# A change to a kernel

A Trainium2 kernel in Tile. Each change is traced through the code before it is run; then its result is given, and at the end why.

## The inputs

From the reference program:

~~~python
D_MODEL = 1024
BATCH = 1
SEQ = 256
DEPTH = 2
HEAD_DIM = 64
ATTN_HEADS = 8
ATTN_WIDTH = ATTN_HEADS * HEAD_DIM
GLA_HEADS = 4
GLA_DK = 64
GLA_DV = 128
GLA_K_WIDTH = GLA_HEADS * GLA_DK
GLA_V_WIDTH = GLA_HEADS * GLA_DV
GLA_GATE_RANK = 16
GLA_TAU = 16.0
GLA_CHUNK = 64
MIX_WIDTH = ATTN_WIDTH + GLA_V_WIDTH
IN_WIDTH = 3 * ATTN_WIDTH + 2 * GLA_K_WIDTH + 2 * GLA_V_WIDTH + GLA_GATE_RANK
D_FF = -(-8 * D_MODEL // (3 * 256)) * 256
ROPE_THETA = 500000.0
ROPE_DIM = HEAD_DIM // 4
DILATED_PATTERNS = ((128, 1), (512, 4), (2048, 16))
N_PATTERNS = len(DILATED_PATTERNS)
N_KEYS = DILATED_PATTERNS[0][0] // DILATED_PATTERNS[0][1] + 1
Q_BLOCK = 128
RMS_EPS = 1e-6
F32 = jnp.float32
DEPTH_2 = 1
N_HEADS_FOX = 8
N_HEADS_MOBA = 8
FOX_WIDTH = N_HEADS_FOX * HEAD_DIM
MOBA_WIDTH = N_HEADS_MOBA * HEAD_DIM
MIX_WIDTH_2 = FOX_WIDTH + MOBA_WIDTH
IN_WIDTH_2 = 3 * FOX_WIDTH + 3 * MOBA_WIDTH + N_HEADS_FOX
MOBA_BLOCK = 256
MOBA_TOPK = 3
MOBA_Q_CHUNK = 64
TOP_K = 4
def setup_inputs(seed=0):
    out = dict(first_inputs(seed))
    for name, value in second_inputs(seed + 1).items():
        if name != "x":
            out[name + "_2"] = value
    return out
def setup_inputs(seed=0):
    import zlib
    import numpy as np
    out = dict(_drawn_inputs(seed))
    spreads = {}
    factors = {'b_ada_2': 4.525,
     'g_pre_mix_2': 6.004,
     'g_post_mix_2': 5.861,
     'b_forget_2': 8.0,
     'rel_bias_2': 3.91,
     'g_pre_ffn_2': 2.726,
     'g_post_ffn_2': 8.0,
     'b_router_2': 6.478,
     'b_gate_up_2': 8.0,
     'b_down_2': 52.876}
    for name, (base, spread) in spreads.items():
        noise = np.random.default_rng([zlib.crc32(name.encode()), seed]).standard_normal(out[name].shape)
        drawn = base * np.exp(spread * noise) if base else spread * noise
        out[name] = jnp.asarray(drawn.astype(out[name].dtype))
    for name, factor in factors.items():
        out[name] = (out[name] * factor).astype(out[name].dtype)
    return out
~~~

## The kernel

This version passes the check below. Parts that the changes do not touch are left out, as marked.

~~~python
import math
from contextlib import ExitStack
import numpy as np
import concourse.bass as bass
import concourse.tile as tile
from concourse import mybir
F32 = mybir.dt.float32
BF16 = mybir.dt.bfloat16
F32R = mybir.dt.float32r
I32 = mybir.dt.int32
U32 = mybir.dt.uint32
AF = mybir.ActivationFunctionType
ALU = mybir.AluOpType
AX = mybir.AxisListType
PSUM = bass.MemoryType.PSUM
DRAM = bass.MemoryType.DRAM
P = 128
T = 256
D = 1024
KC = D // P
DFF = 2816
NF = DFF // P
NE = 32
NEG = -1e30
# ... lines 25 to 31 stand in the diff
NCST = C_CAU + T
C_IOTA = P
def constants():
    c = np.zeros((P, NCST), np.float32)
    p = np.arange(P)
    half = 8
    inv = (np.float32(500000.0) ** (-(np.arange(half, dtype=np.float32) * np.float32(2.0)) / np.float32(16))).astype(np.float32)
    for t in range(2):
        ang = (p + P * t).astype(np.float32)[:, None] * inv[None, :]
        c[:, C_ROPE + 16 * t: C_ROPE + 16 * t + 8] = np.cos(ang)
        c[:, C_ROPE + 16 * t + 8: C_ROPE + 16 * t + 16] = np.sin(ang)
    dist = P + p[:, None] - np.arange(T)[None, :]
    mult = ((dist >= 0) & (dist <= 128)).astype(np.int64)
    mult += (dist >= 0) & (dist % 4 == 0)
    mult += (dist >= 0) & (dist % 16 == 0)
    c[:, C_DIL:C_DIL + T] = np.where(mult > 0, np.log(np.maximum(mult, 1)), NEG)
    c[:, C_CAU:C_CAU + T] = np.where(dist >= 0, 0.0, NEG)
    u = p[:, None]
    t = p[None, :]
    msk = np.zeros((P, P + 7 * 64), np.float32)
    msk[p, p] = 1
    lev = np.zeros((P, 9 * P), np.float32)
    lev[:, :P] = u > t
    lev[:, 8 * P:] = u <= t
    for i, n in enumerate(LEVELS):
        base = t // n * n
        mid = base + n // 2
        right = (t >= mid) & (u >= mid) & (u <= t)
        left = (t < mid) & (u > t) & (u < mid)
        lev[:, (1 + i) * P:(2 + i) * P] = right | left
        same = (u // n) == (t // n)
        right = (t % n >= n // 2)[0]
# ... lines 64 to 70 stand in the diff
    bucket = np.where(d < 16, d, np.minimum(large, 31))
    oh = np.zeros((P, 384), np.float32)
    for j in range(384):
        if j <= 255:
            oh[bucket[255 - j], j] = 1.0
        else:
            oh[32, j] = NEG
    return {"idio": idio, "lev": lev, "msk": msk, "cst": c, "oh": oh, "tri": (p[:, None] < p[None, :]).astype(np.float32)}
def kernel_body(ctx, tc, I, out, stop=None, dbg=None):
    nc = tc.nc
    V, S, G, TE = nc.vector, nc.scalar, nc.gpsimd, nc.tensor
    cpool = ctx.enter_context(tc.tile_pool(name="cpool", bufs=1))
    xpool = ctx.enter_context(tc.tile_pool(name="xpool", bufs=1))
    spool = ctx.enter_context(tc.tile_pool(name="spool", bufs=4))
    ring = ctx.enter_context(tc.tile_pool(name="ring", bufs=4))
    psum = ctx.enter_context(tc.tile_pool(name="psum", bufs=8, space=PSUM))
    dram = ctx.enter_context(tc.tile_pool(name="dram", bufs=1, space=DRAM))
    uid = [0]
    def nm(s):
        uid[0] += 1
        return f"{s}_{uid[0]}"
    def ps():
        return psum.tile([P, 512], F32, tag="ps", name=nm("ps"))
    def wtile():
        return ring.tile([P, 2048], F32, tag="w", name=nm("w"))
    def small(n, tag, dtype=F32, bufs=4):
        return spool.tile([P, n], dtype, tag=tag, name=nm(tag), bufs=bufs)
    h = cpool.tile([P, 2, D], F32, name="h")
    for t in range(2):
        nc.sync.dma_start(h[:, t, :], I["x"][t * P:(t + 1) * P, :])
    idio = cpool.tile([P, 2 * P], F32, name="idio")
    nc.scalar.dma_start(idio, I["idio"])
    ident = idio[:, :P]
    mhalf = cpool.tile([P, 4], F32, name="mhalf")
    G.memset(mhalf, -0.5)
    gate = cpool.tile([P, 2, NE], F32, name="gate")
    posm = cpool.tile([P, 2, NE], F32, name="posm")
# ... lines 108 to 113 stand in the diff
        r = small(4, "rstd")
        if second is not None:
            G.tensor_tensor(out=r[:, :n], in0=ss, in1=second, op=ALU.add)
            ss = r[:, :n]
        G.tensor_scalar(out=r[:, :n], in0=ss, scalar1=1.0 / width, scalar2=EPS, op0=ALU.mult, op1=ALU.add)
        G.tensor_tensor(out=r[:, :n], in0=r[:, :n], in1=mhalf[:, :n], op=ALU.pow)
        return r
    def square_sum(src, dst):
        S.activation(jpool.tile([P, 512], BF16, tag="junk", name=nm("junk"))[:, :src.shape[1]], src, AF.Square, accum_out=dst)
    def row_sums(halves):
        ss = small(2, "ss")
        for i, a in enumerate(halves):
            square_sum(a, ss[:, i:i + 1])
        return ss
    def gain(row, queue=nc.scalar):
        g = npool.tile([P, D], F32, tag="gain", name=nm("gain"), bufs=3)
        queue.dma_start(g, row.partition_broadcast(P))
        return g
    def halves(a):
        return [a[:, i * 512:(i + 1) * 512] for i in range(2)]
    def normed(t, gn, dst=None, shift=None, early=False):
        xn = dst if dst is not None else npool.tile([P, D], F32, tag="xn", name=nm("xn"), bufs=3)
        early = early or shift is not None
        if early:
            for a, b, g in zip(halves(xn), halves(h[:, t, :]), halves(gn)):
                V.tensor_tensor(out=a, in0=b, in1=g, op=ALU.mult)
        ss = row_sums(halves(h[:, t, :]))
        r = rstd_from(ss[:, 0:1], D, ss[:, 1:2])
        for i, a in enumerate(halves(xn)):
            if shift is not None:
                V.scalar_tensor_tensor(a, a, r[:, 0:1], halves(shift)[i], ALU.mult, ALU.add)
            elif early:
                S.activation(a, a, AF.Copy, scale=r[:, 0:1])
            else:
                V.scalar_tensor_tensor(a, halves(h[:, t, :])[i], r[:, 0:1], halves(gn)[i], ALU.mult, ALU.mult)
        return xn
    class Split:
        def __init__(self, hi, lo):
            self.hi, self.lo = hi, lo
        def h(self, kc, tok=slice(0, T)):
            return self.hi[kc // 4][:, kc % 4, tok]
        def l(self, kc, tok=slice(0, T)):
            return self.lo[kc // 4][:, kc % 4, tok]
        def fill(self, src, groups, tok):
            for i, g in enumerate(groups):
                q = ps()
                for j in range(4):
                    TE.transpose(q[:, j * P:(j + 1) * P], src[:, (4 * i + j) * P:(4 * i + j + 1) * P], ident)
                qv = q.rearrange("p (a b) -> p a b", a=4)
                hv = self.hi[g][:, :, tok]
                S.copy(hv, qv)
# ... lines 165 to 167 left out
    def toks(t):
        return slice(t * P, (t + 1) * P)
    def post_norm(t, banks, gp):
        ss = row_sums(banks)
        mg = npool.tile([P, D], F32, tag="xn", name=nm("mg"), bufs=3)
        for a, b, g in zip(halves(mg), banks, halves(gp)):
            V.tensor_tensor(out=a, in0=b, in1=g, op=ALU.mult)
        r = rstd_from(ss[:, 0:1], D, ss[:, 1:2])
        for a, b in zip(halves(h[:, t, :]), halves(mg)):
            V.scalar_tensor_tensor(a, b, r[:, 0:1], a, ALU.mult, ALU.add)
    class Piece:
        def __init__(self, raw, store=None):
            self.raw, self.store, self.w = raw, store, None
        def split(self):
            if self.w is None:
# ... lines 183 to 191 left out
                S.copy(hv, self.raw)
# ... lines 193 to 195 left out
    def mm3(o, ah, al, bh, bl, first, last):
        TE.matmul(o, lhsT=ah, rhs=bh, start=first, stop=False)
        TE.matmul(o, lhsT=al, rhs=bh, start=False, stop=False)
        TE.matmul(o, lhsT=ah, rhs=bl, start=False, stop=last)
# ... lines 200 to 203 left out
    def load_feat(w, c0):
        r = wtile()
        v = r.rearrange("p (k f) -> p k f", k=KC)
        nc.sync.dma_start(v, w[:, c0:c0 + 256].rearrange("(k p) f -> p k f", p=P))
        return [Piece(v[:, :, :P]), Piece(v[:, :, P:])]
    def load_pad(w, c0, n):
        v = wtile()[:, :KC * P].rearrange("p (k f) -> p k f", k=KC)
        G.memset(v, 0.0)
        nc.scalar.dma_start(v[:, :, :n], w[:, c0:c0 + n].rearrange("(k p) f -> p k f", p=P))
        return Piece(v)
    def mm_tok(o, x, piece, k0, nk, ks, t):
        wh, wl = piece.split()
        for k in range(2):
            kc = k0 + k
            sl = slice(k * 512, (k + 1) * 512)
            mm3(o, x.h(kc, toks(t)), x.l(kc, toks(t)), wh[:, sl], wl[:, sl], kc == ks[0], kc == ks[1])
    def mm_feat(o, x, piece):
        wh, wl = piece.split()
        for kc in range(KC):
            sl = slice(kc * P, (kc + 1) * P)
            mm3(o, wh[:, sl], wl[:, sl], x.h(kc), x.l(kc), kc == 0, kc == KC - 1)
    def side(todo, n=1):
        for _ in range(n):
            if todo:
                todo.pop(0)()
    def gemm_tok(w, c0, x, todo):
        o = [ps(), ps()]
        for i, p in enumerate(load_tok(w, c0, 0) + load_tok(w, c0, 4)):
            for t in range(2):
                mm_tok(o[t], x, p, 2 * i, KC, (0, KC - 1), t)
            side(todo)
        return o
    class First:
# ... lines 237 to 243 left out
        def run(self, x, stores, late, done):
            for p, st in zip(self.pieces[1], stores):
                p.store = st
            then = None
            for t in range(2):
                o = [ps(), ps()]
                for b, pieces in zip(o, self.pieces):
                    for i, p in enumerate(pieces):
                        mm_tok(b, x, p, 2 * i, KC, (0, KC - 1), t)
                    if then is not None:
                        then()
                        then = None
                if t == 0:
                    late()
                then = done(t, *o)
            return then
    def gemm_feat(w, c0, x, evac, todo):
        for i in range(2):
            for j, p in enumerate(load_feat(w, c0 + 256 * i)):
                o = ps()[:, :T]
# ... lines 264 to 266 left out
    class Out:
        def __init__(self, w):
            self.w = w
            self.banks = None
        def load(self, g):
            return [(half, 4 * g + 2 * i, p) for half in range(2) for i, p in enumerate(load_tok(self.w, half * 512, 4 * g))]
        def front(self, x, todo):
            self.banks = [[ps(), ps()] for _ in range(2)]
            for half, k0, p in self.load(0):
                for t in range(2):
                    mm_tok(self.banks[t][half], x, p, k0, KC, (0, KC - 1), t)
                side(todo)
            self.back = self.load(1)
        def rear(self, x, t, ready=None):
            for i, (half, k0, p) in enumerate(self.back):
                mm_tok(self.banks[t][half], x, p, k0, KC, (0, KC - 1), t)
                if i == 1 and ready is not None:
                    ready()
    def attention(qT, kbd, v1, bias, dst):
        sa, sb, sc = [], [], []
        for u in range(4):
# ... lines 288 to 290 left out
            def scores(t=t, h0=h0, nk=nk, st=st):
                s = st["s"] = mix.tile([P, 4, T], F32, tag="s", name=nm("s"), bufs=2)
# ... lines 293 to 304 left out
            def transposes(t=t, st=st):
                s = st["s"]
                pT = st["pT"] = mix.tile([P, 2, 4, P], F32, tag="pT", name=nm("pT"), bufs=2)
# ... lines 308 to 343 left out
        V.tensor_tensor(out=a, in0=v, in1=cs[:, 0:8].unsqueeze(1).unsqueeze(1).to_broadcast(ab), op=ALU.mult)
        V.tensor_tensor(out=b, in0=v, in1=cs[:, 8:16].unsqueeze(1).unsqueeze(1).to_broadcast(ab), op=ALU.mult)
        V.tensor_tensor(out=v[:, :, 0, :], in0=a[:, :, 0, :], in1=b[:, :, 1, :], op=ALU.subtract)
        V.tensor_tensor(out=v[:, :, 1, :], in0=a[:, :, 1, :], in1=b[:, :, 0, :], op=ALU.add)
    def log_sigmoid(dst, z, shape, post):
        e = mix.tile(shape, F32, tag="pT", name=nm("lse"), bufs=2)
        V.scalar_tensor_tensor(e, z, -1.0, z, ALU.mult, ALU.min)
        S.activation(e, e, AF.Exp)
        S.activation(e, e, AF.Ln, bias=1.0)
# ... lines 353 to 355 left out
    def ada_step():
        g, kc = divmod(ada["at"], KC)
# ... lines 358 to 369 left out
        V.tensor_tensor(out=m, in0=m, in1=q, op=ALU.add)
# ... lines 371 to 377 left out
    def mixer1(lay, x, start, late, done, ready, gains):
        w = I["w_in"][lay]
        todo = []
        def tile_(shape, tag, bufs=1, dtype=F32):
            return mix.tile(shape, dtype, tag=tag, name=nm(tag), bufs=bufs)
        def f32r(tag, bufs=1, n=1024):
# ... lines 384 to 387 left out
        qT = tile_([P, 4, T], "qT")
# ... lines 389 to 405 left out
        def bias(t, h0, n):
# ... lines 407 to 425 left out
            z = tile_([P, 512], "pT", 2)
# ... lines 427 to 459 left out
        X = tile_([P, 4, P], "X")
        G.memset(A, 0.0)
        kx = [None, None]
        def level(pr, t, i):
# ... lines 464 to 473 left out
            half = [P, 2, P // n, n // 2]
# ... lines 475 to 500 left out
        def att_out(t):
            ss = small(1, "ss1")
# ... lines 503 to 511 left out
        gv = tile_([P, 2, 512], "qT")
# ... lines 513 to 524 left out
        def gla_out(t):
# ... lines 526 to 531 left out
            ss = small(4, "ss4")
# ... lines 533 to 540 left out
                    part.append(tile_([P, 4, T], "pT", 2, F32R))
# ... lines 542 to 544 left out
        end = Out(I["w_out"][lay])
# ... lines 546 to 553 left out
    def ffn1(lay, x, start, late, done, ready):
# ... lines 555 to 559 left out
            return ffn.tile([P, 512], F32, tag="sg", name=nm("sg"), bufs=2)
# ... lines 561 to 565 left out
        then = start.run(x, [store] * 4, late, first)
        for b in range(2, NF // 2):
            ws = [load_feat(I[name][lay], b * 256) for name in ("w_gate", "w_up")]
            for j in range(2):
# ... lines 570 to 577 left out
                G.tensor_tensor(out=al[:, f, :], in0=a, in1=ah[:, f, :].bitcast(F32), op=ALU.subtract)
            ada_step()
            if b == 2:
                then()
        res = [[ps(), ps()], [ps(), ps()]]
        def mm_down(f, p, t, last=None):
            if last is None:
                last = f == NF - 1
            wh, wl = p.split()
            for half in range(2):
                sl = slice(half * 512, (half + 1) * 512)
                mm3(res[t][half], ah[:, f, toks(t)], al[:, f, toks(t)], wh[:, sl], wl[:, sl], f == 0, last)
        pieces = []
        for b in range(NF // 2):
            r = wtile()
            nc.sync.dma_start(r.rearrange("p (k f) -> p k f", k=2), I["w_down"][lay][b * 256:(b + 1) * 256, :].rearrange("(k p) f -> p k f", p=P))
            for k in range(2):
                f = 2 * b + k
                pieces.append(Piece(r[:, k * D:(k + 1) * D], store if NF - 8 <= f < NF - 4 else None))
# ... lines 597 to 603 left out
        done(0, res[0])()
# ... lines 605 to 609 left out
        return done(1, res[1])
    def dump(src):
        nc.sync.dma_start(dbg, src)
    with ExitStack() as cx:
        jpool = cx.enter_context(tc.tile_pool(name="jpool", bufs=1))
        npool = cx.enter_context(tc.tile_pool(name="npool", bufs=1))
        wsp = cx.enter_context(tc.tile_pool(name="wsp", bufs=4))
        def xT():
            return Split(two(xpool.tile([P, KC, T], F32R, tag="xh", name=nm("xh"))), two(xpool.tile([P, KC, T], F32R, tag="xl", name=nm("xl"))))
        gpre = gain(I["mix_pre_norm"][0], nc.sync)
        cst = npool.tile([P, NCST], F32, name="cst")
        msk = npool.tile([P, P + 7 * 64], mybir.dt.uint8, name="msk")
        wlev = npool.tile([P, 9 * P], F32R, name="wlev")
        cond = npool.tile([P, KC], F32, name="cond")
        def early():
            r = wtile()
            nc.scalar.dma_start(r[:, :9 * P], I["lev"])
            S.copy(wlev, r[:, :9 * P])
            rb = mix.tile([P, 8], F32, tag="kx", name="rb", bufs=2)
            G.memset(rb, 1.0)
            nc.gpsimd.dma_start(rb[0:NE, :], I["rel_bias"])
            oh = mix.tile([P, 384], F32, tag="X", name="oh")
            nc.gpsimd.dma_start(oh, I["oh"])
            q = ps()
            TE.matmul(q[0:8, :384], lhsT=rb, rhs=oh, start=True, stop=True)
            rv = mix.tile([8, 384], F32, tag="gkT", name="rv")
# ... lines 636 to 638 left out
        def finish(gpost, gpre, shift, nxt):
            def done(t, banks):
                post_norm(t, banks, gpost())
                xn = normed(t, gpre(), shift=shift() if shift else None)
                return lambda: nxt.fill(xn, (0, 1), toks(t))
            return done
# ... lines 645 to 650 left out
        x.fill(normed(0, gpre, early=True), (0, 1), toks(0))
# ... lines 652 to 655 left out
        late = lambda: x.fill(xn1, (0, 1), toks(1))
        for lay in range(2):
            g = {}
            def late_mix(late=late, lay=lay, g=g):
                late()
                g["mix"] = gain(I["gmix"][lay])
# ... lines 662 to 664 left out
            done = finish(lambda g=g: g["post"], lambda g=g: g["pre"], None, nxt)
            with tc.tile_pool(name="mix", bufs=1, side="right", reuse_waits="tile") as mix:
                late = mixer1(lay, x, starts[2 * lay], late_mix, done, starts[2 * lay + 1].ready, lambda g=g: g["mix"])
                if stop == f"mix{lay}":
# ... lines 669 to 671 left out
            def late_ffn(late=late, lay=lay, g=g):
# ... lines 673 to 676 left out
                else:
                    g["pre"] = gain(I["g_pre_mix"][0])
                    V.scalar_tensor_tensor(g["pre"], mod_row(1), 1.0, g["pre"], ALU.add, ALU.mult)
                    g["shift"] = mod_row(0, "gain", 3)
            nxt = xT()
            done = finish(lambda g=g: g["post"], lambda g=g: g["pre"], (lambda g=g: g["shift"]) if lay else None, nxt)
            with tc.tile_pool(name="ffn", bufs=1, side="right", reuse_waits="tile") as ffn:
                late = ffn1(lay, x, starts[2 * lay + 1], late_ffn, done, starts[2 * lay + 2].ready)
# ... lines 685 to 687 left out
        def mixer2(x, start, late, done):
            w = I["w_in_2"]
            todo = []
            def tile_(shape, tag, bufs=1, dtype=F32):
                return mix.tile(shape, dtype, tag=tag, name=nm(tag), bufs=bufs)
            def f32r(tag, bufs=1, n=1024):
                return tile_([P, n], tag, bufs, F32R)
            kbd_a, kbd_b = [tile_([P, 4, 2, T], "kbd", 2) for _ in range(2)]
            v1_a, v1_b = [tile_([P, 2, 8, 65], "v1", 2) for _ in range(2)]
            keep = [f32r("s", 2), f32r("s", 2), f32r("pT", 2), f32r("pT", 2)]
            mb = tile_([P, 8, T], "mb")
            fT, one, cum = [tile_([8, T], tag) for tag in ("fT", "one", "cum")]
            qT_a, qT_b = [tile_([P, 4, T], "qT", 2) for _ in range(2)]
            keep += [f32r("fb0"), f32r("att"), f32r("fb1", 1, 2048)]
            att_b = tile_([P, 2, 512], "att_b")
            g["router"] = mix.tile([P, KC * NE + NE + P], F32, name="rc")
            for v1, kbd in ((v1_a, kbd_a), (v1_b, kbd_b)):
                G.memset(v1[:, :, :, 64:65], 1.0)
                G.memset(kbd, 0.0)
            def first(t, a, b):
                for v1, o in ((v1_a, a), (v1_b, b)):
                    S.copy(v1[:, t, :, :64], o.rearrange("p (a d) -> p a d", a=8))
            start.run(x, [lambda: keep[0:2], lambda: keep[2:4], lambda: keep[4:6], lambda: (keep[6][:, :1024], keep[6][:, 1024:])], late, first)
            f = ps()[:, :T]
            mm_feat(f, x, load_pad(w, 3072, 8))
            bf = small(1, "bf", bufs=1)
            nc.scalar.dma_start(bf[0:8], I["b_forget"].rearrange("o h -> h o"))
            S.activation(fT, f[0:8], AF.Identity, bias=bf[0:8, 0:1])
# ... lines 716 to 719 left out
            def forget():
                log_sigmoid(fT, fT, [8, T], -1.0)
                G.memset(one, 1.0)
                V.tensor_tensor_scan(cum, one, fT, 0.0, ALU.mult, ALU.add)
                nc.scalar.dma_start(cumd, cum)
                nc.scalar.dma_start(fb1, cumd.partition_broadcast(P))
                G.tensor_tensor(out=fb0, in0=fb1[:, :, :P], in1=cst[:, C_CAU + P:C_CAU + T].unsqueeze(1).to_broadcast([P, 8, P]), op=ALU.add)
                G.tensor_tensor(out=fb1, in0=fb1, in1=cst[:, C_CAU:C_CAU + T].unsqueeze(1).to_broadcast([P, 8, T]), op=ALU.add)
            todo.append(forget)
            att = [tile_([P, 2, 512], "att"), att_b]
# ... lines 730 to 733 left out
            def evac_q(qT):
                return lambda b, o: S.activation(qT[:, b, :], o, AF.Copy, scale=0.125)
            def evac_k(kbd):
                def run(b, o):
                    for a in range(2):
                        rows = slice(64 * a, 64 * a + 64)
                        (V.tensor_copy if a else S.copy)(kbd[rows, b, a, :], o[rows])
# ... lines 741 to 745 left out
            todo += [aa[0], aa[1], lambda: (ab[0](), aa[2]()), lambda: (ac[0](), ab[1](), aa[3]()), lambda: (ac[1](), ab[2]()), lambda: (ac[2](), ab[3]()),
                     lambda: (ac[3](), ba[0]()), ba[2]]
            gemm_feat(w, 1536, x, evac_q(qT_b), todo)
            gemm_feat(w, 2048, x, evac_k(kbd_b), todo)
            side(todo, 99)
            m0 = tile_([P, 2, 4, T], "fb1", 1, F32R)
            m = Split([m0[:, 0]], [m0[:, 1]])
            for t in range(2):
                m.fill(att[0][:, t, :], (0,), toks(t))
            m.hi.append(tile_([P, 4, T], "fb0", 1, F32R))
            m.lo.append(tile_([P, 4, T], "att", 1, F32R))
            bb[0](), ba[1]()
# ... lines 758 to 772 stand in the diff
            g["post"] = gain(I["g_post_mix"][0])
            V.tensor_tensor(out=g["post"], in0=g["post"], in1=mod_row(2), op=ALU.mult)
# ... lines 775 to 780 stand in the diff
            nc.scalar.dma_start(rc[:, KC * NE + NE:], I["tri"])
        xm = xpool.tile([P, 2, D], F32, tag="xh", name="xm")
        xf = xpool.tile([P, KC, T], F32, tag="xl", name="xf")
        def done(t, banks):
            post_norm(t, banks, g["post"])
            if stop == "mix2":
                return lambda: None
            normed(t, g["pre"], dst=xm[:, t, :], shift=g["shift"])
            def rest():
                for c in range(0, KC, 4):
                    q = ps()
                    for j in range(4):
# ... lines 793 to 858 stand in the diff
        blo = mo.tile([P, 512], F32R, name="blo", bufs=1)
# ... lines 860 to 871 stand in the diff
        def etile():
            i = RING2[turn[0] % len(RING2)]
            turn[0] += 1
            if i < 0:
                return wtile()
            return (ring2 if i < 10 else ring3).tile([P, 2048], F32, tag=f"w{i}", name=nm("w2"))
        def gather(xt, pos, n):
            for kc in range(KC):
                q = ps()
                for t in range(2):
                    TE.matmul(q[:, :n], lhsT=xm[:, t, kc * P:(kc + 1) * P], rhs=pos[:, t, :], start=t == 0, stop=t == 1)
                S.copy(xt[:, kc, :], q[:, :n])
        def onehot(dst, slot0, pm, g=None):
            V.tensor_scalar(out=dst, in0=idio[:, C_IOTA + slot0:C_IOTA + slot0 + dst.shape[1]], scalar1=pm, scalar2=g, op0=ALU.is_equal,
                            op1=ALU.bypass if g is None else ALU.mult)
        class Expert:
            def __init__(self, up, down):
                self.up, self.down, self.ws, self.wd = up, down, [], []
            def load(self, n):
                for _ in range(n):
                    r = etile()
                    if len(self.ws) < KC:
# ... lines 894 to 898 left out
        def g1(banks, xt, ws, kcs):
            for kc in kcs:
                for b in range(2):
                    for a in range(2):
                        c0 = b * D + a * 512
                        TE.matmul(banks[b][64 * a:64 * a + 64, :], lhsT=xt[:, kc, :], rhs=ws[kc][:, c0:c0 + 512], start=False, stop=kc == KC - 1)
        def bias(banks, e):
            pick = mo.tile([P, 4, 64], F32R, tag="pick", name=nm("pick"), bufs=1)
            G.tensor_copy(pick, ident.rearrange("p (q e) -> p q e", q=4)[:, :, e:e + 1].to_broadcast([P, 4, 64]))
            for part in (bhi, blo):
                for b in range(2):
                    TE.matmul(banks[b], lhsT=pick[:, 2 * b:2 * b + 2, :].rearrange("p a n -> p (a n)"), rhs=part, start=part is bhi, stop=False)
        def act(a, banks, o=""):
            n = a.shape[1]
            sg = mo.tile([P, n], F32, tag=o + "sg", name=nm("sg"), bufs=1)
            ln = mo.tile([P, n], F32, tag=o + "ln", name=nm("ln"), bufs=1)
            V.tensor_scalar(out=a, in0=banks[0], scalar1=7.0, scalar2=None, op0=ALU.min)
            S.activation(sg, a, AF.Sigmoid, scale=1.702)
            V.tensor_scalar(out=ln, in0=banks[1], scalar1=7.0, scalar2=-7.0, op0=ALU.min, op1=ALU.max)
            V.tensor_tensor(out=a, in0=a, in1=sg, op=ALU.mult)
            V.scalar_tensor_tensor(a, ln, 1.0, a, ALU.add, ALU.mult)
        def g2(a, wd, y, row):
# ... lines 921 to 927 stand in the diff
                for b in range(2):
                    c0 = (f % 2) * D + b * 512
# ... lines 930 to 949 stand in the diff
                onehot(pos[:, t, :], slot0, pm(t))
            xt = mo.tile([P, KC, 32], F32, tag="oxt", name=nm("oxt"), bufs=1)
            q = ps()
            for kc in range(KC):
                for t in range(2):
                    TE.matmul(q[:, 32 * kc:32 * kc + 32], lhsT=xm[:, t, kc * P:(kc + 1) * P], rhs=pos[:, t, :], start=t == 0, stop=t == 1)
            S.copy(xt.rearrange("p k n -> p (k n)"), q[:, :KC * 32])
            return xt
        def extra_in(a, xt, sel, ws):
            banks = [ps()[:, :256] for _ in range(2)]
            for k, part in enumerate((bhi, blo)):
                for b in range(2):
                    for i in range(4):
                        TE.matmul(banks[b][32 * i:32 * i + 32, :], lhsT=sel(2 * b + i // 2).to_broadcast([P, 32]),
                                  rhs=part[:, 256 * (i % 2):256 * (i % 2) + 256].bitcast(F32), start=k == 0, stop=False)
            for kc in range(KC):
                for b in range(2):
                    for i in range(4):
                        c0 = b * D + 256 * i
                        TE.matmul(banks[b][32 * i:32 * i + 32, :], lhsT=xt[:, kc, :], rhs=ws[kc][:, c0:c0 + 256], start=False, stop=kc == KC - 1)
            act(a, banks, "o")
        def extra_out(a, slot0, pm, gt, wd):
            pg = mo.tile([P, 2, 32], F32, tag="opg", name=nm("opg"), bufs=1)
            for t in range(2):
                onehot(pg[:, t, :], slot0, pm(t), gt(t))
            q = ps()
            for j in range(2):
# ... lines 977 to 982 stand in the diff
                    c0 = (f % 2) * D + 256 * i
# ... lines 984 to 996 stand in the diff
            w = Expert(lambda kc: I["w_gate_up"][e, kc * P:(kc + 1) * P, :], lambda b: I["w_down_2"][e, b * 256:(b + 1) * 256, :])
            banks = [ps(), ps()]
            xe = xt[:, :, 96 * (e % 2):96 * (e % 2) + 96]
            w.load(AHEAD)
            bias(banks, e)
            g1(banks, xe[:, :, 0:64], w.ws, range(AHEAD))
# ... lines 1003 to 1008 stand in the diff
            rows = slice(64 * j, 64 * j + 64)
            w, banks, xe = nxt
            w.load(KC + KC // 2 - AHEAD)
            g1(banks, xe[:, :, 0:64], w.ws, range(AHEAD, KC))
            a = mo.tile([P, 512], F32, tag="g", name=nm("g"), bufs=1)
            act(a, banks)
            n = nc.values_load(cnt[0:1, e:e + 1], engines=[mybir.EngineType.PE, mybir.EngineType.Activation, mybir.EngineType.DVE],
                               min_val=0, max_val=T)
            more = [mo.tile([P, 256], F32, tag="og", name=nm("og"), bufs=2) for _ in range(2)]
            pm, gt = (lambda t: posm[:, t, e:e + 1]), (lambda t: gate[:, t, e:e + 1])
            sel = lambda q: ident[:, NE * q + e:NE * q + e + 1]
            with tc.If(n > 64):
# ... lines 1021 to 1055 stand in the diff
            with tc.For_i(0, NE, 1) as ei:
                w = Expert(lambda kc: I["w_gate_up"][bass.ds(ei, 1), kc * P:(kc + 1) * P, :].rearrange("o p f -> (o p) f"),
                           lambda b: I["w_down_2"][bass.ds(ei, 1), b * 256:(b + 1) * 256, :].rearrange("o p f -> (o p) f"))
                w.load(KC + KC // 2)
                for c in range(4):
                    a1 = mo.tile([P, 256], F32, tag="og", name=nm("og"), bufs=2)
                    extra_in(a1, extra_xt(32 * c, lambda t: now[:, t, 0:1]), lambda q: now[:, 4 + q, 0:1], w.ws)
# ... lines 1063 to 1074 stand in the diff
    return {
        "x": a["x"][0], **constants(), "c": a["c_2"][0].reshape(KC, P).T,
        "gmix": np.concatenate([a["attn_out_norm"], a["gla_out_norm"]], 1), "mix_pre_norm": a["mix_pre_norm"], "ffn_pre_norm": a["ffn_pre_norm"],
        "g_pre_mix": a["g_pre_mix_2"], "g_pre_ffn": a["g_pre_ffn_2"],
        "mix_post_norm": a["mix_post_norm"], "ffn_post_norm": a["ffn_post_norm"], "w_in": a["w_in"],
        "gla_w_gate_up": a["gla_w_gate_up"], "gla_b_gate": a["gla_b_gate"], "w_out": a["w_out"], "w_gate": a["w_gate"],
        "w_up": a["w_up"], "w_down": a["w_down"], "w_ada": a["w_ada_2"][0], "b_ada": a["b_ada_2"], "g_post_mix": a["g_post_mix_2"],
        "w_in_2": a["w_in_2"][0], "b_forget": a["b_forget_2"], "rel_bias": a["rel_bias_2"], "w_out_2": a["w_out_2"][0],
        "g_post_ffn": a["g_post_ffn_2"], "w_router": a["w_router_2"][0], "b_router": a["b_router_2"],
        "w_gate_up": a["w_gate_up_2"][0], "b_gate_up": a["b_gate_up_2"][0], "w_down_2": a["w_down_2"][0], "b_down": a["b_down_2"][0],
    }
_OUTS = [((T, D), "float32")]
def kernel(**inputs):
# ... lines 1088 to 1091 left out
    for name, a in layout(inputs).items():
        a = np.ascontiguousarray(a)
        arrays[f"in_{name}_dram"] = a
        aps[name] = nc.dram_tensor(f"in_{name}_dram", a.shape, mybir.dt.from_np(a.dtype), kind="ExternalInput").ap()
    out = nc.dram_tensor("out_0_dram", (T, D), F32, kind="ExternalOutput").ap()
# ... lines 1097 to 1100 left out
    return r.results[0]["out_0_dram"].reshape(1, T, D)
~~~

## The check

Each version is built for the chip and then run in the instruction-level simulator with its race detector on. The run must end, and the outputs must be finite and agree with the reference within bounds. A version can fail by a data race, a semaphore race, a deadlock, NaN or inf, wrong values, a read of memory that it has not written, or a refusal by the build. The simulator fills memory that was never written with NaN and refuses most reads of bytes that still belong to an earlier tile. Tile gives a tile its slot at its first write; tiles of one tag take their slots in the order in which the code first writes them, while other ready work may be reordered; a deadlock over slots is found when the kernel is built.

## Change 1, to the kernel above

~~~diff
--- before.py
+++ after.py
@@ -25,7 +25,7 @@
 EPS = 1e-6
 LEVELS = (128, 64, 32, 16, 8, 4, 2)
 AHEAD = 2
-RING2 = (-1, 0, 1, -1, 2, 3, -1, 4, 5, -1, 6, 10, 11, 7, 8, 9)
+RING2 = (-1, 0, 1, -1, 2, 3, -1, 4, 5, -1, 6, 10, 11, 12, 7, 8, 9)
 C_ROPE = 0
 C_DIL = C_ROPE + 32
 C_CAU = C_DIL + T
@@ -64,7 +64,7 @@
         msk[:, P + i * 64:P + (i + 1) * 64] = (same & (u % n < n // 2))[:, right]
     idio = np.zeros((P, 2 * P), np.float32)
     idio[p, p] = 1.0
-    idio[:, C_IOTA:] = np.arange(P)[None, :]
+    idio[:, C_IOTA:] = np.arange(1, P + 1)[None, :]
     d = np.arange(T)
     f = np.maximum(d, 1).astype(np.float32)
     large = 16 + (np.log(f / np.float32(16)) / np.float32(math.log(128 / 16)) * np.float32(16)).astype(np.int32)
@@ -108,6 +108,7 @@
     cnt = cpool.tile([P, NE + 1], I32, name="cnt")
     toep = dram.tile([P, 8, 384], F32, name="toep")
     modd = dram.tile([6, D], F32, name="modd")
+    lastd = dram.tile([1, D], F32, name="lastd")
     cumd = dram.tile([8, T], F32, name="cumd")
     def rstd_from(ss, width, second=None):
         n = ss.shape[1]
@@ -758,15 +759,14 @@
             todo += [lambda: (bc[0](), bb[2](), ba[3]()), lambda: (bc[2](), bb[1]()), lambda: (bc[1](), bb[3]()), lambda: (bc[3](), m.fill(att[1][:, 0, :], (1,), toks(0)))]
             end = Out(I["w_out_2"])
             end.front(m, todo)
-            bd = tile_([P, D], "qT", 2)
-            G.memset(bd, 0.0)
-            nc.scalar.dma_start(bd[0:NE, :], I["b_down"])
             end.rear(m, 0)
             m.fill(att[1][:, 1, :], (1,), toks(1))
             done(0, end.banks[0])()
             end.rear(m, 1)
-            done(1, end.banks[1])()
-            return bd
+            rest = done(1, end.banks[1])
+            if stop != "mix2":
+                route(0)
+            rest()
         g = {}
         def late_mix(late=late):
             late()
@@ -775,6 +775,11 @@
             g["pre"] = gain(I["g_pre_ffn"][0])
             V.scalar_tensor_tensor(g["pre"], mod_row(4), 1.0, g["pre"], ALU.add, ALU.mult)
             g["shift"] = mod_row(3, "gain", 3)
+            gf = npool.tile([P, 2 * 8], F32, tag="gf", name="gf")
+            nc.scalar.dma_start(gf[:, 0:8], I["g_post_ffn"].rearrange("o (p c) -> (o p) c", c=8))
+            nc.scalar.dma_start(gf[:, 8:16], modd[5:6].rearrange("o (p c) -> (o p) c", c=8))
+            G.tensor_tensor(out=gf[:, 0:8], in0=gf[:, 0:8], in1=gf[:, 8:16], op=ALU.mult)
+            nc.scalar.dma_start(lastd.rearrange("o (p c) -> (o p) c", c=8), gf[:, 0:8])
             rc = g["router"]
             nc.scalar.dma_start(rc[:, :KC * NE].rearrange("p (k e) -> p k e", k=KC), I["w_router"].rearrange("(k p) e -> p k e", p=P))
             nc.scalar.dma_start(rc[:, KC * NE:KC * NE + NE], I["b_router"][0].partition_broadcast(P))
@@ -793,66 +798,56 @@
                         TE.transpose(q[:, j * P:(j + 1) * P], xm[:, t, (c + j) * P:(c + j + 1) * P], ident)
                     (V.tensor_copy if c else S.copy)(xf[:, c:c + 4, toks(t)], q.rearrange("p (a b) -> p a b", a=4))
             return rest
+        iot = idio[:, C_IOTA:C_IOTA + NE]
+        def route(t):
+            if t == 0:
+                rw = g["rw"] = mix.tile([P, 512], F32, tag="att_b", name="rw")
+                G.memset(rw[:, :P], 1.0)
+            rw, rc = g["rw"], g["router"]
+            wr, br = rc[:, :KC * NE].rearrange("p (k e) -> p k e", k=KC), rc[:, KC * NE:KC * NE + NE]
+            sel, lg, ex = (rw[:, P + NE * (3 * t + i):P + NE * (3 * t + i + 1)] for i in range(3))
+            q = ps()
+            for kc in range(KC):
+                TE.matmul(q[:, :NE], lhsT=xf[:, kc, t * P:(t + 1) * P], rhs=wr[:, kc, :], start=kc == 0, stop=kc == KC - 1)
+            V.tensor_tensor(out=lg, in0=q[:, :NE], in1=br, op=ALU.add)
+            top = spool.tile([P, 8], F32, tag="top", name=nm("top"), bufs=2)
+            V.max(top, lg)
+            ntop = spool.tile([P, 1], F32, tag="ntop", name=nm("ntop"), bufs=2)
+            V.tensor_scalar_mul(ntop, top[:, 0:1], -1.0)
+            eg = spool.tile([P, 4], F32, tag="eg", name=nm("eg"), bufs=2)
+            se = spool.tile([P, 1], F32, tag="se", name=nm("se"), bufs=2)
+            S.activation(eg, top[:, 0:4], AF.Exp, bias=ntop[:, 0:1], accum_out=se)
+            S.activation(ex, lg, AF.Exp, bias=ntop[:, 0:1])
+            ix = spool.tile([P, 8], U32, tag="ix", name=nm("ix"), bufs=2)
+            V.max_index(ix, top, lg)
+            ixf = spool.tile([P, 8], F32, tag="ixf", name=nm("ixf"), bufs=2)
+            V.tensor_scalar_add(ixf, ix, 1.0)
+            V.tensor_scalar(out=sel, in0=iot, scalar1=ixf[:, 0:1], scalar2=None, op0=ALU.is_equal)
+            for j in range(1, 4):
+                V.scalar_tensor_tensor(sel, iot, ixf[:, j:j + 1], sel, ALU.is_equal, ALU.add)
+            V.reciprocal(se, se)
+            V.scalar_tensor_tensor(gate[:, t, :], ex, se[:, 0:1], sel, ALU.mult, ALU.mult)
+        def slots():
+            rw, tri = g["rw"], g["router"][:, KC * NE + NE:]
+            ones = rw[:, :P]
+            sel = [rw[:, P + 3 * NE * t:P + 3 * NE * t + NE] for t in range(2)]
+            for t in range(2):
+                q = ps()
+                TE.matmul(q[:, :NE], lhsT=tri, rhs=sel[t], start=True, stop=t == 0)
+                if t:
+                    TE.matmul(q[:, :NE], lhsT=ones, rhs=sel[0], start=False, stop=True)
+                V.scalar_tensor_tensor(posm[:, t, :], q[:, :NE], 1.0, sel[t], ALU.add, ALU.mult)
+            q = ps()
+            for t in range(2):
+                TE.matmul(q[:, :NE], lhsT=ones, rhs=sel[t], start=t == 0, stop=t == 1)
+            V.tensor_copy(cnt[:, :NE], q[:, :NE])
+            V.tensor_reduce(out=cnt[:, NE:NE + 1], in_=q[:, :NE], axis=AX.X, op=ALU.max)
         with tc.tile_pool(name="mix", bufs=1, side="right", reuse_waits="tile") as mix:
-            bd = mixer2(x, starts[4], late_mix, done)
+            mixer2(x, starts[4], late_mix, done)
             if stop == "mix2":
                 return dump(h)
-            rc = g["router"]
-            wr, br, tri = rc[:, :KC * NE].rearrange("p (k e) -> p k e", k=KC), rc[:, KC * NE:KC * NE + NE], rc[:, KC * NE + NE:]
-            rw = mix.tile([P, D], F32, tag="att_b", name="rw")
-            ones, sel = rw[:, :P], rw[:, P:P + 2 * NE].rearrange("p (t e) -> p t e", t=2)
-            gT = rw[:, 768:]
-            G.memset(ones, 1.0)
-            G.memset(gT, 0.0)
-            iot = idio[:, C_IOTA:C_IOTA + NE]
-            for t in range(2):
-                q = ps()
-                for kc in range(KC):
-                    TE.matmul(q[:, :NE], lhsT=xf[:, kc, t * P:(t + 1) * P], rhs=wr[:, kc, :], start=kc == 0, stop=kc == KC - 1)
-                lg = rw[:, 192 + NE * t:192 + NE * (t + 1)]
-                V.tensor_tensor(out=lg, in0=q[:, :NE], in1=br, op=ALU.add)
-                top = spool.tile([P, 8], F32, tag="top", name=nm("top"), bufs=2)
-                V.max(top, lg)
-                ix = spool.tile([P, 8], U32, tag="ix", name=nm("ix"), bufs=2)
-                V.max_index(ix, top, lg)
-                ixf = spool.tile([P, 8], F32, tag="ixf", name=nm("ixf"), bufs=2)
-                V.tensor_copy(ixf, ix)
-                ntop = spool.tile([P, 1], F32, tag="ntop", name=nm("ntop"), bufs=2)
-                V.tensor_scalar_mul(ntop, top[:, 0:1], -1.0)
-                eg = spool.tile([P, 4], F32, tag="eg", name=nm("eg"), bufs=2)
-                se = spool.tile([P, 1], F32, tag="se", name=nm("se"), bufs=2)
-                S.activation(eg, top[:, 0:4], AF.Exp, bias=ntop[:, 0:1], accum_out=se)
-                V.reciprocal(se, se)
-                V.tensor_scalar_mul(eg, eg, se[:, 0:1])
-                oh4, og4 = (rw[:, 256 + P * (2 * t + i):256 + P * (2 * t + i + 1)].rearrange("p (j e) -> p j e", j=4) for i in range(2))
-                for j in range(4):
-                    V.tensor_scalar(out=oh4[:, j, :], in0=iot, scalar1=ixf[:, j:j + 1], scalar2=None, op0=ALU.is_equal)
-                    V.tensor_scalar(out=og4[:, j, :], in0=iot, scalar1=ixf[:, j:j + 1], scalar2=eg[:, j:j + 1], op0=ALU.is_equal, op1=ALU.mult)
-                V.tensor_reduce(out=sel[:, t, :], in_=oh4.rearrange("p j e -> p e j"), axis=AX.X, op=ALU.add)
-                V.tensor_reduce(out=gate[:, t, :], in_=og4.rearrange("p j e -> p e j"), axis=AX.X, op=ALU.add)
-            for t in range(2):
-                q = ps()
-                TE.matmul(q[:, :NE], lhsT=tri, rhs=sel[:, t, :], start=True, stop=t == 0)
-                if t:
-                    TE.matmul(q[:, :NE], lhsT=ones, rhs=sel[:, 0, :], start=False, stop=True)
-                V.scalar_tensor_tensor(posm[:, t, :], q[:, :NE], 1.0, sel[:, t, :], ALU.add, ALU.mult)
-                V.tensor_scalar_add(posm[:, t, :], posm[:, t, :], -1.0)
-            q = ps()
-            for t in range(2):
-                TE.matmul(q[:, :NE], lhsT=ones, rhs=sel[:, t, :], start=t == 0, stop=t == 1)
-            V.tensor_copy(cnt[:, :NE], q[:, :NE])
-            V.tensor_reduce(out=cnt[:, NE:NE + 1], in_=q[:, :NE], axis=AX.X, op=ALU.max)
-            acc = xpool.tile([P, 2, D], F32, tag="xl", name="acc")
-            q = ps()
-            for t in range(2):
-                TE.transpose(q[0:NE, t * P:(t + 1) * P], gate[:, t, :], ident)
-            S.copy(gT[0:NE, :], q[0:NE, :T])
-            for t in range(2):
-                for half in range(2):
-                    sl = slice(half * 512, (half + 1) * 512)
-                    q = ps()
-                    TE.matmul(q, lhsT=gT[:, t * P:(t + 1) * P], rhs=bd[:, sl], start=True, stop=True)
-                    V.tensor_copy(acc[:, t, sl], q)
+            route(1)
+            slots()
     with ExitStack() as cx:
         mo = cx.enter_context(tc.tile_pool(name="mo", bufs=2, reuse_waits="tile"))
         bhi = mo.tile([P, 512], F32R, name="bhi", bufs=1)
@@ -860,12 +855,14 @@
         ball = mo.tile([P, 512], F32, tag="y", name="ball")
         for q in range(4):
             nc.scalar.dma_start(ball[NE * q:NE * q + NE, :], I["b_gate_up"][:, 512 * q:512 * q + 512])
+        bd = mo.tile([P, D], F32, tag="y", name="bd")
+        G.memset(bd, 0.0)
+        nc.scalar.dma_start(bd[0:NE, :], I["b_down"])
+        acc = xpool.tile([P, 2, D], F32, tag="xl", name="acc")
         S.copy(bhi, ball)
         V.tensor_sub(blo, ball, bhi.bitcast(F32))
         oy = mo.tile([P, D], F32, name="oy", bufs=1)
         oT = mo.tile([P, T], F32, name="oT", bufs=1)
-        G.memset(oy, 0.0)
-        G.memset(oT, 0.0)
         ring2 = cx.enter_context(tc.tile_pool(name="ring2", bufs=1, side="right", reuse_waits="tile"))
         ring3 = cx.enter_context(tc.tile_pool(name="ring3", bufs=1, reuse_waits="tile"))
         turn = [0]
@@ -921,7 +918,7 @@
             q = ps()
             for j in range(4):
                 TE.transpose(q[:, j * P:(j + 1) * P], a[:, j * P:(j + 1) * P], ident)
-            aT = mo.tile([P, 4, P], F32, tag="aT", name=nm("aT"))
+            aT = mo.tile([P, 4, P], F32, tag="aT", name=nm("aT"), bufs=1)
             S.copy(aT.rearrange("p a b -> p (a b)"), q)
             q = ps()
             for f in range(KC):
@@ -930,20 +927,19 @@
                     TE.matmul(q[64 * b:64 * b + 64, :], lhsT=aT[:, f % 4, 64 * (f // 4):64 * (f // 4) + 64], rhs=wd[f // 2][:, c0:c0 + 512], start=f == 0, stop=f == KC - 1)
             S.copy(y[row:row + 64, 0:512], q[0:64, :])
             V.tensor_copy(y[row:row + 64, 512:1024], q[64:128, :])
-        def combine(pg, y, pT):
+        def turned(pT, pg):
             n = pg.shape[2]
             q = ps()
             for t in range(2):
                 TE.transpose(q[0:n, t * P:(t + 1) * P], pg[:, t, :], ident)
             S.copy(pT[0:n, :], q[0:n, :T])
-            for t in range(2):
+        def combine(pT, y, ts=(0, 1)):
+            for t in ts:
                 for half in range(2):
                     sl = slice(half * 512, (half + 1) * 512)
                     q = ps()
                     TE.matmul(q, lhsT=pT[:, t * P:(t + 1) * P], rhs=y[:, sl], start=True, stop=True)
                     V.tensor_tensor(out=acc[:, t, sl], in0=acc[:, t, sl], in1=q, op=ALU.add)
-        def pair_out(pg, y):
-            combine(pg, y, mo.tile([P, T], F32, tag="pT", name=nm("pT"), bufs=1))
         def extra_xt(slot0, pm):
             pos = mo.tile([P, 2, 32], F32, tag="opos", name=nm("opos"), bufs=1)
             for t in range(2):
@@ -977,6 +973,7 @@
                 TE.transpose(q[:, j * P:(j + 1) * P], a[:, j * P:(j + 1) * P], ident)
             aT = mo.tile([P, 2, P], F32, tag="oaT", name=nm("oaT"), bufs=1)
             S.copy(aT.rearrange("p a b -> p (a b)"), q[:, :256])
+            turned(oT, pg)
             q = ps()[:, :256]
             for f in range(KC):
                 for i in range(4):
@@ -984,13 +981,13 @@
                     TE.matmul(q[32 * i:32 * i + 32, :], lhsT=aT[:, f % 2, 32 * (f // 2):32 * (f // 2) + 32], rhs=wd[f // 2][:, c0:c0 + 256], start=f == 0, stop=f == KC - 1)
             for i in range(4):
                 (V.tensor_copy if i % 2 else S.copy)(oy[0:32, 256 * i:256 * i + 256], q[32 * i:32 * i + 32, :])
-            combine(pg, oy, oT)
+            combine(oT, oy)
         def gathered(e):
             pos = mo.tile([P, 2, 2 * 96], F32, tag="pos", name=nm("pos"), bufs=1)
             for j in range(2):
                 for t in range(2):
                     onehot(pos[:, t, 96 * j:96 * j + 96], 0, posm[:, t, e + j:e + j + 1])
-            xt = mo.tile([P, KC, 2 * 96], F32, tag="xt", name=nm("xt"))
+            xt = mo.tile([P, KC, 2 * 96], F32, tag="xt", name=nm("xt"), bufs=1)
             gather(xt, pos, 2 * 96)
             return xt
         def begin(e):
@@ -1003,6 +1000,17 @@
             return w, banks, xe
         xt = gathered(0)
         nxt = begin(0)
+        gT = mo.tile([P, T], F32, tag="pT", name="gT", bufs=1)
+        G.memset(gT, 0.0)
+        q = ps()
+        for t in range(2):
+            TE.transpose(q[0:NE, t * P:(t + 1) * P], gate[:, t, :], ident)
+        S.copy(gT[0:NE, :], q[0:NE, :T])
+        for t in range(2):
+            for half in range(2):
+                q = ps()
+                TE.matmul(q, lhsT=gT[:, toks(t)], rhs=bd[:, half * 512:(half + 1) * 512], start=True, stop=True)
+                V.tensor_copy(acc[:, t, half * 512:(half + 1) * 512], q)
         y = pg = last = None
         for e in range(NE):
             j = e % 2
@@ -1021,35 +1029,36 @@
                 extra_in(more[0], xe[:, :, 64:96], sel, w.ws)
                 with tc.If(n > 96):
                     extra_in(more[1], extra_xt(96, pm), sel, w.ws)
-            if e + 1 < NE:
+            if e + 1 == NE:
+                gp2 = mo.tile([P, D], F32, tag="xt", name="gp2", bufs=1)
+                nc.scalar.dma_start(gp2, lastd[0].partition_broadcast(P))
+            else:
                 if j:
                     xt = gathered(e + 1)
                 nxt = begin(e + 1)
             if j == 0:
                 if last is not None:
-                    pair_out(*last)
+                    combine(*last)
                 y = mo.tile([P, D], F32, tag="y", name=nm("y"))
                 pg = mo.tile([P, 2, P], F32, tag="pg", name=nm("pg"))
             for t in range(2):
                 onehot(pg[:, t, rows], 0, posm[:, t, e:e + 1], gate[:, t, e:e + 1])
+            if j:
+                pT = mo.tile([P, T], F32, tag="pT", name=nm("pT"), bufs=1)
+                turned(pT, pg)
             g2(a, w.wd, y, 64 * j)
             with tc.If(n > 64):
                 extra_out(more[0], 64, pm, gt, w.wd)
                 with tc.If(n > 96):
                     extra_out(more[1], 96, pm, gt, w.wd)
             if j:
-                last = pg, y
-        pair_out(*last)
-        gp2 = mo.tile([P, D], F32, tag="xt", name="gp2")
-        nc.scalar.dma_start(gp2, I["g_post_ffn"][0].partition_broadcast(P))
-        gtf = mo.tile([P, D], F32, tag="xt", name="gtf")
-        nc.scalar.dma_start(gtf, modd[5].partition_broadcast(P))
-        V.tensor_tensor(out=gp2, in0=gp2, in1=gtf, op=ALU.mult)
+                last = pT, y
         cmax = spool.tile([1, 1], I32, name="cmax")
         V.tensor_copy(cmax, cnt[0:1, NE:NE + 1])
         most = nc.values_load(cmax[0:1, 0:1], min_val=0, max_val=T)
         with tc.If(most > 128):
-            now, then = [mo.tile([P, 8, NE], F32, tag="y", name=nm("now")) for _ in range(2)]
+            both = mo.tile([P, 2, 8, NE], F32, tag="y", name="both")
+            now, then = both[:, 0], both[:, 1]
             V.tensor_scalar_add(now[:, 0:2, :], posm, -128.0)
             V.tensor_copy(now[:, 2:4, :], gate)
             V.tensor_copy(now[:, 4:8, :], ident.rearrange("p (q e) -> p q e", q=4))
@@ -1063,12 +1072,16 @@
                     extra_out(a1, 32 * c, lambda t: now[:, t, 0:1], lambda t: now[:, 2 + t, 0:1], w.wd)
                 V.tensor_copy(then[:, :, :NE - 1], now[:, :, 1:])
                 V.tensor_copy(now[:, :, :NE - 1], then[:, :, :NE - 1])
+        ss = [small(2, "ss") for _ in range(2)]
         for t in range(2):
-            ss = spool.tile([P, 1], F32, tag="ss", name=nm("ss"))
-            S.activation(mo.tile([P, D], F32, tag="y", name=nm("junk")), acc[:, t, :], AF.Square, accum_out=ss)
-            r = rstd_from(ss, D)
-            V.scalar_tensor_tensor(acc[:, t, :], acc[:, t, :], r[:, 0:1], gp2, ALU.mult, ALU.mult)
-            V.tensor_add(h[:, t, :], h[:, t, :], acc[:, t, :])
+            combine(*last, ts=(t,))
+            for i, a in enumerate(halves(acc[:, t, :])):
+                S.activation(mo.tile([P, 512], F32, tag="sg", name=nm("junk"), bufs=1), a, AF.Square, accum_out=ss[t][:, i:i + 1])
+        for t in range(2):
+            r = rstd_from(ss[t][:, 0:1], D, ss[t][:, 1:2])
+            for a, g, b in zip(halves(acc[:, t, :]), halves(gp2), halves(h[:, t, :])):
+                V.tensor_tensor(out=a, in0=a, in1=g, op=ALU.mult)
+                V.scalar_tensor_tensor(b, a, r[:, 0:1], b, ALU.mult, ALU.add)
             nc.sync.dma_start(out[t * P:(t + 1) * P, :], h[:, t, :])
 def layout(inputs):
     a = {k: np.ascontiguousarray(v) for k, v in inputs.items()}
~~~

### Trace

**Step 1. The hunks in order.**
- RING2 gains entry 12 (17 entries), which `etile` sends to `ring3` as tag `w12`, 8 KiB per partition.
- The iota half of `idio` becomes 1..128.
- New DRAM tile `lastd` [1, D].
- `mixer2` drops `bd` (tag `qT`) and calls `route(0)` between `done(1, ...)` and its `rest`.
- `late_mix` builds `gf` in `npool` and sends the gain product to `lastd`.
- The router is split into `route(t)` and `slots()`; `rw` [P, 512] keeps tag `att_b`; `posm` loses its `- 1`.
- `bd` moves to `mo` tag `y`, and `acc` is created after it. The memsets of `oy` and `oT` go.
- `aT` and `xt` go to one buffer.
- `combine` takes a ready `pT`; `turned` makes it; `extra_out` calls `turned(oT, pg)` and `combine(oT, oy)`.
- The `b_down` seed of `acc` moves behind `begin(0)`, with `gT` in tag `pT`.
- `gp2` reads `lastd` into tag `xt`; `both` replaces two `y` tiles; the tail norm is by halves.

**Step 2. Ring and space.** Sequence 17: four `-1` entries against `ring` with `bufs=4`, and thirteen single tags 0..12. Expert 0 takes positions 0..11; the two ahead for expert 1 take 12 and 13; its last ten take 14, 15, 16, 0..6, whose old tiles belong to expert 0. Those are released by expert 0's `g1` and its first If block, written before expert 1's second `w.load`. Expert 31 ends after 384 loads, 384 mod 17 = 10, so the loop body takes positions 10..16 and 0..4, twelve different slots. Space: plus 8192 bytes for `w12`, minus 8·192·4 = 6144 for `xt`, minus 2048 for `aT`; the net is 0 in that phase. `gf` adds 64 bytes of payload in `npool`, whose total cannot be formed.

**Step 3. Does the shift of numbering agree everywhere?** Top indices 0..31 become `ixf` 1..32 through `V.tensor_scalar_add(ixf, ix, 1.0)`, compared with `iot` 1..32. `posm` is (rank+1)·sel: rank 0 gives 1, rank 63 gives 64, unselected 0. `onehot` with slot0 = 64 and width 32 compares with 65..96, ranks 64..95. In the tail loop `now` is `posm - 128`, so rank 128 gives 1, and unselected gives -128, matching nothing. Numbering is consistent in the printed lines.

**Step 4. Router values and order.** `route(0)` reads `xf` columns 0..127, written by `done(0, end.banks[0])()`, which calls `rest` earlier. Columns 128..255 come from `rest()` before `route(1)`. `rw` waits for `att_b`, last read by `m.fill(att[1][:, 1, :], (1,), toks(1))`, earlier in the code. Column use: t = 0 takes 128..223, t = 1 takes 224..319, inside 512, and `slots` reads 128+96t, the same `sel`. `gate` = exp(lg - top)·(1/se)·sel equals the previous softmax over four. The pointer scalars are [P, 1] fp32 in SBUF, and each Vector instruction has at most one PSUM tensor input. Tile supplies the waits.

**Step 5. Is `modd` row 5 written when `late_mix` reads it?** `late_mix` already reads rows 2, 3 and 4 in the same place; the body of `ada_step` is left out, so row 5 is not proved by printed lines. It is left open at low weight. `lastd` itself is wholly written: 128·8 = 1024 elements, before `gp2` reads it.

**Step 6. Tag `y` and tag `pT`.** The tag `y` order is `ball`, `bd`, y(0), y(2), and so on. y(0) waits for the copy and subtraction of `ball`; y(2) waits for the four `bd` matmuls, written before the loop. `gT` is the first `pT`; the pair's `pT` at e = 1 follows its matmuls. At e = 2 `combine(*last)` reads `pT` before e = 3 makes a new one. At the end y(30) is live while `both` takes y(28)'s slot, released by the combine at e = 30. Two tiles there would have needed y(30)'s slot; one does not. No cycle.

**Step 7. Operands of the pair combine.** For j = 0 and 1 `onehot` fills `pg` columns 0..63 and 64..127, so `turned` has n = 128 and writes all of `pT`. `g2` writes y rows 0..63 and 64..127. The seed matmul has `gT` and `bd` zeroed by memsets and then rows 0..31 filled. Every contracted row is written.

**Step 8. Operands of the extra combine.** The removed lines are `G.memset(oy, 0.0)` and `G.memset(oT, 0.0)`. Who else writes `oy` and `oT`? In `extra_out`, `pg` is [P, 2, 32], so in `turned` n = 32, and `S.copy(pT[0:n, :], q[0:n, :T])` writes `oT` rows 0..31. The four copies write `oy[0:32, 256 * i:256 * i + 256]`, rows 0..31. Then `combine(oT, oy)` issues `TE.matmul(q, lhsT=pT[:, t * P:(t + 1) * P], rhs=y[:, sl], ...)` with all 128 partitions of both. Rows 32..127 of both are contracted and nothing in the new version writes them: `turned` and the copies are the only writers, and `combine` has no row limit. The page on the Tensor engine states that a matmul computes `lhsT.T @ rhs`, so every partition row enters the sum. The zeros had made those 96 rows harmless.

**Step 9. Is that matmul executed?** It stands in `tc.If(n > 64)` for each expert, and again in the `most > 128` loop. There are 256·4 = 1024 choices over 32 experts, a mean of 32. An expert needs more than twice the mean. The inputs scale `b_router_2` by 6.478 and `b_ada_2` by 4.525, the latter feeding a shift common to all tokens through `mod_row(3, ...)`; both pull the tokens towards the same experts. Counts above 64 are probable but not computable from the printed lines. If none occurs, the lines are skipped and the fault stays silent.

**Step 10. What does the read meet?** `oy` and `oT` are in `mo`, opened after the earlier pools closed, so rows 32..127 hold either never-written fill or bytes of earlier tiles. The simulator refuses the latter, and the former is a read of unwritten memory. If they held the fill, NaN into `acc` would be the consequence if the read were let through.

**Step 11. Remaining places.** `gp2` takes the `xt` slot at e = 31, after the `xe[:, :, 64:96]` read in the If above it. With one `xt` buffer, `gathered(e + 1)` waits for the same earlier reads. The `junk` tile uses tag `sg`, 512 wide like the `sg` tile in `act`. `ss[t]` has both columns written before `rstd_from`. These close.

**Step 12. Weighing.** The only fault found is the loss of the zeroing of `oy` and `oT`, met at the first expert with more than 64 tokens. The forecast is a refused read of rows that this tile never wrote; NaN in the output is the second choice, and a pass needs every expert to stay at 64 or fewer.

Verdict before the run: it reads memory that it has not written, or goes out of bounds (chance of passing: 8 in 100).

### Result

The version read memory that it had not written, or went out of bounds.

~~~text
RuntimeError: Attempt to read data for sbuf tensor oT_7996 (id: 1156) accessed memory that's potentially conflicting with
  - wlev_99 (line 623, 
~~~

## Trying a fix

Step 8 found this fault. The tile `oT_7996` (id 1156) is the stationary operand in `combine(oT, oy)`; the conflicting bytes belong to `wlev_99`, to which line 623 belongs, before the message is cut. Restoring both memsets supplies rows 32..127 once, before any If block.

~~~diff
--- before.py
+++ after.py
@@ -864,4 +864,6 @@
         oy = mo.tile([P, D], F32, name="oy", bufs=1)
         oT = mo.tile([P, T], F32, name="oT", bufs=1)
+        G.memset(oy, 0.0)
+        G.memset(oT, 0.0)
         ring2 = cx.enter_context(tc.tile_pool(name="ring2", bufs=1, side="right", reuse_waits="tile"))
         ring3 = cx.enter_context(tc.tile_pool(name="ring3", bufs=1, reuse_waits="tile"))
~~~

Both tiles get a full first write outside the If blocks, so all 128 contracted rows are owned and zero beyond row 31, while `turned` and the four copies rewrite only rows 0..31. No space or tag order changes. The memsets stood here in the passing version. What remains is a fault the stop hid: row 5 of `modd`, the later numbering, or the tail loop. These traced clean or rest on left-out lines, so a pass is likely. Chance of passing: 88 in 100.

The patched version passed the check.

The run confirms that zeroing both tiles again ends the refusal, and that nothing it hid fails the check; the patched version was not run on a chip. The patch cures the fault and gives up only the removal of the two memsets. Another place to mend is `combine`, by contracting only the rows that `turned` filled; no run tested that, nor either memset alone.

## Why change 1 failed

A matmul contracts every partition row of its two operands, so each row needs an owner and a harmless value. The page "TensorE: Matmul & The Clock Gate" of the Trainium skill gives `lhsT.T @ rhs`. Before the change the two memsets protected these rows. On a chip, 96 stale rows would enter every extra sum and, unless their products cancel or are zero, spoil `acc` (not run).

The trace in hindsight. The forecast was right, and step 8 decided it. Step 5 rested on the left-out body of `ada_step` and was left open; the patched version, which still reads `modd[5:6]`, passed, so row 5 was written in that run. Step 9 could only estimate the token counts; `oT` has no printed reader outside `extra_out`, so an extra path was likely taken. Step 10 left open whether the rows held fill or an earlier tile; the message names an earlier tile, `wlev_99`, for `oT`, and says nothing of `oy`.

To carry over. When a change removes the zeroing of a tile, list which of its bytes the remaining writers cover, and compare them with the bytes that each later reader takes; for a matmul these include every contracted row, in both operands.
